# A change to a kernel

A Trainium2 kernel in Tile. Each change is traced through the code before it is run; then its result is given, and at the end why.

## The inputs

From the reference program:

~~~python
D_MODEL = 1024
BATCH = 1
SEQ = 512
DEPTH = 1
HEAD_DIM = 64
N_HEADS = D_MODEL // HEAD_DIM
DIL_HEADS = N_HEADS // 2
SB_HEADS = N_HEADS - DIL_HEADS
DIL_WIDTH = DIL_HEADS * HEAD_DIM
SB_WIDTH = SB_HEADS * HEAD_DIM
QKV_WIDTH = 3 * DIL_WIDTH + 3 * SB_WIDTH
DILATED_BRANCHES = ((128, 1), (512, 4), (2048, 16))
ROPE_DIM = HEAD_DIM // 4
ROPE_THETA = 500000.0
Q_BLOCK = 128
PEER_HEADS = 8
N_SUBKEYS = 128
N_EXPERTS = N_SUBKEYS * N_SUBKEYS
PEER_KEY_DIM = 256
PEER_TOPK = 16
TOKEN_BLOCK = 128
LN_EPS = 1e-5
DEEPNORM_ALPHA = (2.0 * DEPTH) ** 0.25
DEEPNORM_BETA = (8.0 * DEPTH) ** -0.25
kernel_name = "hybrid_dilated_stickbreak_peer_deepnorm"
_drawn_inputs = setup_inputs
def setup_inputs(seed: int = 0) -> dict:
    key = jax.random.key(seed)
    ks = jax.random.split(key, 12)
    f32 = jnp.float32
    x = jax.random.normal(ks[0], (BATCH, SEQ, D_MODEL), f32)
    col_scale = jnp.concatenate([
        jnp.ones((2 * DIL_WIDTH,), f32), jnp.full((DIL_WIDTH,), DEEPNORM_BETA, f32),
        jnp.ones((2 * SB_WIDTH,), f32), jnp.full((SB_WIDTH,), DEEPNORM_BETA, f32)])
    w_in = jax.random.normal(ks[1], (DEPTH, D_MODEL, QKV_WIDTH), f32) * (D_MODEL ** -0.5) * col_scale
    w_out = jax.random.normal(ks[2], (DEPTH, D_MODEL, D_MODEL), f32) * (D_MODEL ** -0.5) * DEEPNORM_BETA
    ln1_g = 1.0 + 0.02 * jax.random.normal(ks[3], (DEPTH, D_MODEL), f32)
    ln1_b = 0.02 * jax.random.normal(ks[4], (DEPTH, D_MODEL), f32)
    peer_wq = jax.random.normal(ks[5], (DEPTH, D_MODEL, PEER_HEADS * PEER_KEY_DIM), f32) * (D_MODEL ** -0.5)
    peer_sub_keys = jax.random.normal(ks[6], (DEPTH, PEER_HEADS, 2, N_SUBKEYS, PEER_KEY_DIM // 2), f32) \
        * ((PEER_KEY_DIM // 2) ** -0.5)
    peer_u = jax.random.normal(ks[7], (DEPTH, N_EXPERTS, D_MODEL), f32) * (D_MODEL ** -0.5)
    peer_v = jax.random.normal(ks[8], (DEPTH, N_EXPERTS, D_MODEL), f32) * DEEPNORM_BETA * (PEER_HEADS ** -0.5)
    ln2_g = 1.0 + 0.02 * jax.random.normal(ks[9], (DEPTH, D_MODEL), f32)
    ln2_b = 0.02 * jax.random.normal(ks[10], (DEPTH, D_MODEL), f32)
    return {"x": x, "w_in": w_in, "w_out": w_out, "ln1_g": ln1_g, "ln1_b": ln1_b,
            "peer_wq": peer_wq, "peer_sub_keys": peer_sub_keys, "peer_u": peer_u,
            "peer_v": peer_v, "ln2_g": ln2_g, "ln2_b": ln2_b}
def setup_inputs(seed=0):
    import zlib
    import numpy as np
    out = dict(_drawn_inputs(seed))
    spreads = {}
    factors = {}
    for name, (base, spread) in spreads.items():
        noise = np.random.default_rng([zlib.crc32(name.encode()), seed]).standard_normal(out[name].shape)
        drawn = base * np.exp(spread * noise) if base else spread * noise
        out[name] = __import__('jax').numpy.asarray(drawn.astype(out[name].dtype))
    for name, factor in factors.items():
        out[name] = (out[name] * factor).astype(out[name].dtype)
    return out
~~~

## The kernel

This version passes the check below. Parts that the changes do not touch are left out, as marked.

~~~python
from contextlib import ExitStack
from itertools import cycle
import numpy as np
import concourse.bass as bass
import concourse.tile as tile
from concourse import mybir
from concourse._compat import with_exitstack
F32 = mybir.dt.float32
F32R = mybir.dt.float32r
BF16 = mybir.dt.bfloat16
I32 = mybir.dt.int32
U32 = mybir.dt.uint32
AF = mybir.ActivationFunctionType
OP = mybir.AluOpType
AX = mybir.AxisListType
PSUM = bass.MemoryType.PSUM
P = 128
S = 512
D = 1024
KD = D // P
NT = S // P
HD = 64
NH = 8
PH = 8
TOPK = 16
NSEL = PH * TOPK
ALPHA = float(np.float32(2.0 ** 0.25))
EPS = 1e-5
NEG = -1.0e30
FMIN = -3.0e38
CUTS = [16, 8, 5, 4, 3, 2, 2, 2] + [1] * 8
OFFS = [sum(CUTS[:i]) for i in range(16)]
NCAND = sum(CUTS)
def make_consts():
    half = 8
    inv_freq = (np.float32(500000.0) ** (-np.arange(half, dtype=np.float32) * np.float32(2.0) / np.float32(16))).astype(np.float32)
    ang = np.arange(S, dtype=np.float32)[:, None] * inv_freq[None, :]
    c, s_ = np.cos(ang), np.sin(ang)
    cs = np.concatenate([c, c, -s_, s_], axis=1).astype(np.float32)
    cs = np.ascontiguousarray(cs.reshape(NT, P, 32).transpose(1, 0, 2))
    t = np.arange(P)[:, None]
    s = np.arange(P)[None, :]
    blocks = []
    for delta in range(NT - 1, -1, -1):
        d = delta * P + t - s
        mult = ((d >= 0) & (d <= 128)).astype(np.float64) + ((d >= 0) & (d % 4 == 0)) + ((d >= 0) & (d % 16 == 0))
        with np.errstate(divide="ignore"):
            blocks.append(np.where(mult > 0, -np.log(mult), -NEG))
    mask_a = np.concatenate(blocks, axis=1).astype(np.float32)
    mask_b = np.where(t < s, 0.0, NEG).astype(np.float32)
    tri = np.where(t >= s, -1.0, 0.0).astype(np.float32)
    offs = np.array(OFFS, np.float32)
    doff = np.diff(np.array([0] + OFFS, np.float32))
    iota = np.arange(16, dtype=np.float32)
    small = np.concatenate([offs, doff, iota, np.arange(P, dtype=np.float32)])
    small = np.ascontiguousarray(np.broadcast_to(small[None, :], (P, 48 + P)).astype(np.float32))
    return {"c_cs": cs, "c_maska": mask_a, "c_maskb": mask_b, "c_tri": tri, "c_small": small,
            "c_ident": np.eye(P, dtype=np.float32)}
PARTS = (0,), (1, 2, 3)
SPAN = slice(0, P), slice(P, S)
ND = S - 2 * P
GRP = 16
NG32 = ND // GRP
CG = 8
TG = 4
LEAD = 30
KT = 6
MIXB = (5, 4, 2)
PRE0 = 64
QGATH = 3
QH = 2
PRE1 = 7
GSTEP = 24
GBUF = 3
GB1, GB2, GB0 = 5, 4, 2
NG = 4 * P
GEND = P - 8
WBUF = 4
GST = 64
MAGIC = 12582912.0
PRE = 2 * P - 8
@with_exitstack
def build(ctx, nc, tc, a):
    def open_pool(stack, name, side, bufs=1, space=None):
        kw = {"space": space} if space is not None else {}
        return stack.enter_context(tc.tile_pool(name=name, bufs=bufs, side=side, **kw))
    const = open_pool(ctx, "const", "left")
    keep = open_pool(ctx, "keep", "left")
    ps_h = open_pool(ctx, "ps_h", "left", 2, PSUM)
    front = ctx.enter_context(ExitStack())
    ps_f = open_pool(front, "ps_f", "right", 1, PSUM)
    gat = open_pool(ctx, "gat", "right")
    rqs = ExitStack()
    rp = open_pool(rqs, "rp", "right")
    xsp = open_pool(rqs, "xsp", "right")
    wsp = open_pool(rqs, "wsp", "right")
    rq = open_pool(rqs, "rq", "right")
    wst = open_pool(ctx, "wst", "left", 2)
    qs = ExitStack()
    qkv = open_pool(qs, "qkv", "left")
    work = open_pool(qs, "work", "left", 2)
    qws = ExitStack()
    qw = open_pool(qws, "qw", "left")
    def high(pool, src, shape, nm, bufs=2):
        hi = pool.tile(shape, F32R, name=nm + "h", bufs=bufs)
        lo = pool.tile(shape, F32R, name=nm + "l", bufs=bufs)
        nc.scalar.activation(hi, src, AF.Copy)
        return hi, lo
    def low(src, parts):
        nc.vector.tensor_sub(parts[1], src, parts[0].bitcast(F32))
    def mm3(ps, ah, al, bh, bl, first, last, **kw):
        nc.tensor.matmul(ps, ah, bh, start=first, stop=False, **kw)
        nc.tensor.matmul(ps, ah, bl, start=False, stop=False, **kw)
        nc.tensor.matmul(ps, al, bh, start=False, stop=last, **kw)
    def wload(src, shape):
        w = wst.tile(shape, F32, name="w", bufs=WBUF)
        nc.sync.dma_start(w, src)
        parts = high(wsp, w, shape, "w")
        low(w, parts)
        return parts
    mm_banks = cycle(("m0", "m1", "m2"))
    def bank(nm):
        if nm == "mm":
            nm = next(mm_banks)
        return (ps_h if nm == "h" else ps_f).tile([P, 512], F32, name=nm, bufs=2 if nm == "h" else 1)
    def half_stats(r, st, i):
        nc.vector.bn_stats(st[:, i], r[:, i * 512:(i + 1) * 512])
    def stats_tile():
        return keep.tile([P, 2, 6], F32, name="st", bufs=4)
    def stats(st):
        s_ = stats_steps(st)
        next(s_)
        return next(s_)
    def stats_steps(st):
        mv = keep.tile([P, 2], F32, name="mv", bufs=2)
        nc.vector.bn_aggr(mv, st.rearrange("p a b -> p (a b)"))
        w = keep.tile([P, 4], F32, name="lw", bufs=2)
        nc.vector.tensor_scalar_add(w[:, 0:1], mv[:, 1:2], EPS)
        nc.scalar.activation(w[:, 1:2], w[:, 0:1], AF.Ln)
        nc.scalar.activation(w[:, 2:3], w[:, 1:2], AF.Exp, scale=-0.5)
        yield mv
        nc.vector.tensor_mul(w[:, 3:4], w[:, 2:3], w[:, 2:3])
        nc.vector.tensor_mul(w[:, 3:4], w[:, 3:4], w[:, 0:1])
        nc.vector.tensor_scalar(w[:, 3:4], w[:, 3:4], -0.5, 1.5, op0=OP.mult, op1=OP.add)
        nc.vector.tensor_mul(w[:, 2:3], w[:, 2:3], w[:, 3:4])
        yield mv, w[:, 2:3]
    def transpose4(src, nm="tr"):
        tr = bank(nm).rearrange("p (j t) -> p j t", j=4)
        for j in range(4):
            nc.tensor.transpose(tr[:, j], src[:, j * P:(j + 1) * P], ident)
        return tr
    nc.scalar.preload_act_table_set("natural_log_exp_and_others")
    ones = const.tile([P, 1], F32, name="ones")
    nc.vector.memset(ones, 1.0)
    x2 = keep.tile([P, NT, D], F32, name="x2")
    gate0 = keep.tile([P, NSEL], F32, name="gate0")
    eidx = [[keep.tile([P, NSEL // 2], I32, name=f"eidx{t}{e}") for e in range(2)] for t in range(2)]
    hg = keep.tile([P, NSEL], F32, name="hg")
    gate1 = keep.tile([P, NSEL], F32, name="gate1")
    hg1 = keep.tile([P, NSEL], F32, name="hg1")
    gd = tc.dram_tile([P, P // CG - 1, NG32 - 1, CG, GRP], F32, name="gd")
    xh = xsp.tile([P, KD, S - P], F32R, name="x2h")
    xl = xsp.tile([P, KD, S - P], F32R, name="x2l")
    x0f = xsp.tile([P, KD, P], F32, name="x0f")
    o0f = xsp.tile([P, KD, P], F32, name="o0f")
    kA = qkv.tile([P, 4, S], F32, name="kA")
    kB = qkv.tile([P, 4, S], F32, name="kB")
    qA, qB = {}, {}
    v = qkv.tile([P, NT, D], F32, name="v")
    ident = const.tile([P, P], F32, name="c_ident")
    cs = qw.tile([P, NT, 32], F32, name="c_cs")
    small = const.tile([P, 48 + P], F32, name="c_small")
    iota = small[:, 48:]
    smallb = const.tile([P, 48], BF16, name="smallb")
    def xs(tb, k):
        sl = slice((tb - 1) * P, tb * P)
        return xh[:, k, sl], xl[:, k, sl]
    def split_x(k, t):
        nc.scalar.activation(xh[:, k], t, AF.Copy)
        nc.vector.tensor_sub(xl[:, k], t, xh[:, k].bitcast(F32))
    def rotary(q, tb):
        c_ = cs[:, tb, None, :]
        t1 = qw.tile([P, NH, 16], F32, name="t1")
        t2 = qw.tile([P, NH, 16], F32, name="t2")
        nc.vector.tensor_mul(t1, q[:, :, 0:16], c_[:, :, 0:16].to_broadcast([P, NH, 16]))
        nc.vector.tensor_mul(t2[:, :, 0:8], q[:, :, 8:16], c_[:, :, 16:24].to_broadcast([P, NH, 8]))
        nc.vector.tensor_mul(t2[:, :, 8:16], q[:, :, 0:8], c_[:, :, 24:32].to_broadcast([P, NH, 8]))
        nc.vector.tensor_add(q[:, :, 0:16], t1, t2)
    def turn(q, dst):
        tr = bank("tr").rearrange("p (j t) -> p j t", j=4)
        for j in range(4):
            nc.tensor.transpose(tr[:, j], q[:, 2 * j:2 * j + 2].rearrange("p h d -> p (h d)"), ident)
        nc.scalar.activation(dst, tr, AF.Copy)
    GROUPS = ("rot", kA, 1.0), ("tok", 0, 1.0), ("rot", qA, -0.125), ("t", kB, 1.0), ("tok", 512, 1.0), ("t", qB, 0.125)
    def target(g, pair):
        dst = GROUPS[g][1]
        if isinstance(dst, dict):
            dst[pair] = qkv.tile([P, 4, len(PARTS[pair]) * P], F32, name=f"q{'AB'[dst is qB]}{pair}")
            return dst[pair]
        return dst if isinstance(dst, int) else dst[:, :, SPAN[pair]]
    def place_tok(tb, kind, dst, scale, ps):
        if kind == "tok":
            nc.scalar.activation(v[:, tb, dst:dst + 512], ps, AF.Copy)
            return
        q = qw.tile([P, NH, HD], F32, name="q", bufs=2)
        nc.scalar.activation(q.rearrange("p h d -> p (h d)"), ps, AF.Copy, scale=scale)
        if kind == "rot":
            rotary(q, tb)
        turn(q, dst)
    def project_block0():
        for g, (kind, _, scale) in enumerate(GROUPS):
            dst = target(g, 0)
            ps = bank("mm")
            wd, kn = (256, 4) if kind == "t" else (512, 2)
            for i in range(4):
                ch, kq = (i // 2, i % 2) if kind == "t" else (0, i)
                w = wst.tile([P, kn, wd], F32, name="w", bufs=WBUF)
# ... lines 218 to 233 left out
    def project_in():
        tbs = PARTS[1]
        n = len(tbs)
        for g, (kind, _, scale) in enumerate(GROUPS):
# ... lines 238 to 240 left out
            for i in range(4):
                ch, kq = (i // 2, i % 2) if kind == "t" else (0, i)
                if g == 0:
                    for k in range(2):
                        t = qw.tile([P, 3 * P], F32, name="xt", bufs=2)
                        nc.sync.dma_start(t, a["xT"][:, 2 * kq + k, P:])
                        split_x(2 * kq + k, t)
                wh, wl = wload(a["w_in"][g, i].rearrange("p (k c) -> p k c", k=kn), [P, kn, wd])
                if kind == "t" and kq == 0:
                    pst = [bank("mm") for _ in range(2)]
                for k in range(kn):
# ... lines 252 to 259 left out
                    if k < kn - 1:
                        yield
                if kind == "t" and kq == 1:
                    for j in range(2):
                        nc.scalar.activation(dst[:, 2 * ch + j], pst[j][:, :n * P], AF.Copy, scale=scale)
# ... lines 265 to 268 left out
    def group(tb):
        st = {"po": bank("h")}
        for n_ in ("nm", "z", "rz"):
            st[n_] = work.tile([P, NH], F32, name=n_, bufs=3)
        return st
    def head_a(tb, h, st, tag):
        n = (tb + 1) * P
        rows = slice((h % 2) * 64, (h % 2) * 64 + 64)
        ps = bank(tag)
        nc.tensor.matmul(ps[:, :n], qA[tb > 0][rows, h // 2, max(tb - 1, 0) * P:max(tb, 1) * P], kA[rows, h // 2, :n], start=True, stop=True)
        yield
        s_ = work.tile([P, 512], F32, name="su", bufs=5)
        nc.vector.tensor_tensor_reduce(s_[:, :n], ps[:, :n], maska[:, (3 - tb) * P:], 1.0, 3.0e38,
                                       op0=OP.add, op1=OP.min, accum_out=st["nm"][:, h:h + 1])
        yield
        nc.scalar.activation(s_[:, :n], s_[:, :n], AF.Exp, bias=st["nm"][:, h:h + 1], scale=-1.0, accum_out=st["z"][:, h:h + 1])
# ... lines 285 to 298 left out
    def head_b(tb, h, st, tag):
# ... lines 300 to 302 left out
        for kb in range(tb + 1):
            nc.tensor.matmul(ps[:, kb], kB[rows, h // 2, kb * P:(kb + 1) * P], qB[tb > 0][rows, h // 2, max(tb - 1, 0) * P:max(tb, 1) * P],
                             start=kb == 0, stop=False, skip_group_check=True)
        nc.tensor.matmul(ps[:, tb], identb, maskb, start=False, stop=True, skip_group_check=True)
        yield
        zf = ps.rearrange("p b t -> p (b t)")[:, :n]
        u = work.tile([P, 512], F32, name="su", bufs=5)
# ... lines 310 to 312 left out
        yield
        nc.vector.scalar_tensor_tensor(u[:, :n], zf, 0.0, u[:, :n], op0=OP.max, op1=OP.add)
        yield
        nc.tensor.matmul(zf, tri, u[:, :n], start=False, stop=tb == 0, skip_group_check=True)
# ... lines 317 to 321 left out
        at = u.rearrange("p (b t) -> p b t", b=4)
# ... lines 323 to 325 left out
    def close_a(st):
        o = work.tile([P, 512], F32, name="o", bufs=3)
        nc.vector.reciprocal(st["rz"], st["z"])
        nc.vector.tensor_mul(o.rearrange("p (h d) -> p h d", h=NH), st["po"].rearrange("p (h d) -> p h d", h=NH), st["rz"][:, :, None].to_broadcast([P, NH, HD]))
        return o
    def close_b(st):
        o = work.tile([P, 512], F32, name="o", bufs=3)
        nc.scalar.activation(o, st["po"], AF.Copy)
        return o
    def heads(tb, done, one, close, k0):
        st = group(tb)
        for h in range(NH):
            for _ in one(tb, h, st, next(tags)):
                pass
            yield
        done.append((close(st), tb, k0))
    def heads_a(tb, done):
        return heads(tb, done, head_a, close_a, 0)
    def heads_b(tb, done):
        return heads(tb, done, head_b, close_b, 4)
    def xcol(tb, ks):
        return x1[:, ks] if tb == 1 else xf[:, ks, (tb - 2) * P:(tb - 1) * P]
    def place(done):
        for o, tb, k0 in done:
            tr = transpose4(o)
            if tb:
                nc.scalar.activation(xcol(tb, slice(k0, k0 + 4)), tr, AF.Copy)
                continue
            nc.scalar.activation(o0f[:, k0:k0 + 4], tr, AF.Copy)
        done.clear()
    def epilogue(kind, tb, st):
        o = (close_a if kind == "a" else close_b)(st)
        yield
        place([(o, tb, 0 if kind == "a" else 4)])
        yield
    def attend_a(tb):
        done = []
        yield from heads_a(tb, done)
        place(done)
    def attend_b(tb):
        done = []
        yield from heads_b(tb, done)
        place(done)
    def x0(ks):
        return x0f[:, ks]
    def until(main, side, ratio):
        n = 0
        for _ in main:
            n += 1
            while n >= ratio:
                n -= ratio
                next(side, None)
    def chain(*steps):
        for s_ in steps:
            yield from s_
    def run(*steps):
        ratio = steps[-1] if isinstance(steps[-1], tuple) else (1,) * len(steps)
        for _ in mix(*steps[:len(ratio)], ratio):
            pass
    def mix(*steps):
        ratio = steps[-1]
        live = [(s_, r) for s_, r in zip(steps, ratio)]
        while live:
            for s_, r in list(live):
                for _ in range(r):
                    if next(s_, s_) is s_:
                        live.remove((s_, r))
                        break
                    yield
    def head(steps, n):
        for _ in range(n):
            if next(steps, steps) is steps:
                return
            yield
    sts = {}
    top, topi = {}, {}
    def add_out(tb, c, ps):
        sl = slice(c * 512, (c + 1) * 512)
        nc.vector.scalar_tensor_tensor(x2[:, tb, sl], x2[:, tb, sl], ALPHA, ps, op0=OP.mult, op1=OP.add)
        if c == 0:
            sts[tb] = stats_tile()
        half_stats(x2[:, tb], sts[tb], c)
    def wraw(src, shape):
        w = wst.tile(shape, F32, name="w", bufs=WBUF)
        nc.sync.dma_start(w, src)
        return w
    def project_first():
        for c in range(2):
            ps = bank("h")
            for kq in range(4):
                w = wraw(a["w_out"][c, kq], [P, 2, 512])
                for k in range(2):
                    kk = 2 * kq + k
                    nc.tensor.matmul(ps, o0f[:, kk], w[:, k], start=kk == 0, stop=kk == KD - 1)
                yield
            add_out(0, c, ps)
    wo, ln1 = {}, []
    def load_out():
        for c in range(2):
            for kq in range(4):
                wo[c, kq] = wop.tile([P, 2, 512], F32, name=f"wo{c}{kq}")
                nc.scalar.dma_start(wo[c, kq], a["w_out"][c, kq])
                yield
        for n in ("ln1_g", "ln1_b"):
            ln1.append(wop.tile([P, D], F32, name=n))
            nc.scalar.dma_start(ln1[-1], a[n].to_broadcast([P, D]))
            yield
    def project_out(tb):
        for c in range(2):
            ps = bank(("m2", "tr")[c])
            for kq in range(4):
                for k in range(2):
                    kk = 2 * kq + k
                    nc.tensor.matmul(ps, xcol(tb, kk), wo[c, kq][:, k], start=kk == 0, stop=kk == KD - 1)
                yield
            if c == 0:
                yield
            add_out(tb, c, ps)
    def normalize(tb):
        t = [] if tb == 0 else ln1
        if tb == 0:
            for n in ("ln1_g", "ln1_b"):
                t.append(wst.tile([P, D], F32, name="w", bufs=WBUF))
# ... lines 449 to 461 left out
        for g in range(2):
            tr = transpose4(r[:, g * 512:(g + 1) * 512], "a" if g and tb == 0 else "tr")
            ks = slice(4 * g, 4 * g + 4)
            if tb:
# ... lines 466 to 469 left out
    def topk16(tb, i, sc):
        for _ in topk_ops(tb, i, sc):
            pass
    def topk_ops(tb, i, sc):
        s2 = rq.tile([P, P], F32, name="s2", bufs=3)
        nc.vector.max(top[tb][:, i, 0:8], sc)
        yield
        nc.vector.max_index(topi[tb][:, i, 0:8], top[tb][:, i, 0:8], sc)
        yield
        nc.vector.match_replace(s2, top[tb][:, i, 0:8], sc, FMIN)
        yield
        nc.vector.max(top[tb][:, i, 8:16], s2)
        yield
        nc.vector.max_index(topi[tb][:, i, 8:16], top[tb][:, i, 8:16], s2)
        yield
    def keys(c):
        skT = rq.tile([P, 2, P], F32, name="skT", bufs=2)
        nc.sync.dma_start(skT, a["skT"][:, 2 * c:2 * c + 2])
        return skT
    def tops(tbs):
        for tb in tbs:
            p = r1 if tb == 1 else rp
            top[tb] = p.tile([P, 16, 16], F32, name=f"top{tb}")
            topi[tb] = p.tile([P, 16, 16], U32, name=f"topi{tb}")
    def query_first():
        tops((0,))
        ws = [wraw(a["peer_wq"][:, 0, kh], [P, 4, 256]) for kh in range(2)]
        for c in range(8):
            skT = keys(c)
            sc = rq.tile([P, 3, P], F32, name="sc", bufs=2)
            for j in range(2):
# ... lines 501 to 504 left out
                qT = rq.tile([P, 3 * P], F32, name="qT", bufs=2)[:, :P]
# ... lines 506 to 515 left out
    def load_q(c):
        if c < 8:
            for kh in range(2):
                wqt[c, kh] = wq.tile([P, 4, 256], F32, name="wq", bufs=4)
                nc.sync.dma_start(wqt[c, kh], a["peer_wq"][:, c, kh])
            skt[c] = keys(c)
    def q_mm(it, tbs):
        c, j = it // 2, it % 2
        if it not in qps:
            qps[it] = bank("ab"[j])[:, :3 * P]
        fresh = 1 in tbs
        for kk in range(KD):
            w = wqt[c, kk // 4][:, kk % 4, j * P:(j + 1) * P]
            if fresh:
                nc.tensor.matmul(qps[it][:, :P], w, x1[:, kk], start=kk == 0, stop=kk == KD - 1, skip_group_check=True)
            lo, hi = max(tbs[0], 2), tbs[-1] + 1
            nc.tensor.matmul(qps[it][:, (lo - 1) * P:(hi - 1) * P], w, xf[:, kk, (lo - 2) * P:(hi - 2) * P], start=False, stop=kk == KD - 1, skip_group_check=True)
    def q_copy(it):
        qts[it] = rq.tile([P, 3 * P], F32, name="qT", bufs=2)
        nc.scalar.activation(qts[it], qps.pop(it), AF.Copy)
    def q_scores(it):
        qT, skT = qts.pop(it), skt[it // 2]
        psc = bank(("m0", "m1")[it % 2])[:, :3 * P]
        for t in range(3):
            sl = slice(t * P, (t + 1) * P)
            nc.tensor.matmul(psc[:, sl], qT[:, sl], skT[:, it % 2], start=True, stop=True)
        scs[it] = rq.tile([P, 3, P], F32, name="sc", bufs=3)
        nc.scalar.activation(scs[it].rearrange("p t n -> p (t n)"), psc, AF.Copy)
    def route_steps(tb, h0=0, n=PH):
        hs = slice(h0, h0 + n)
        ks = slice(h0 * 16, (h0 + n) * 16)
        NK = n * 16
        def rt(shape, nm, dt=F32):
            return rq.tile(shape, dt, name=nm, bufs=1)
# ... lines 550 to 562 left out
        def best_ops(h):
            c2 = rq.tile([P, NCAND], F32, name="c2", bufs=2)
            nc.vector.max(best[:, h, 0:8], cand[:, h])
            yield
            nc.vector.max_index(posu[:, h, 0:8], best[:, h, 0:8], cand[:, h])
            yield
            nc.vector.match_replace(c2, best[:, h, 0:8], cand[:, h], FMIN)
            yield
            nc.vector.max(best[:, h, 8:16], c2)
            yield
            nc.vector.max_index(posu[:, h, 8:16], best[:, h, 8:16], c2)
            yield
# ... lines 575 to 596 left out
        HS = H2 * 16
        big = [P, H2, 16, 16]
        for e in range(n // H2):
# ... lines 600 to 603 left out
            ge = (rq if tb else wst).tile([P, HS, 16], F32, name="w", bufs=1 if tb else WBUF)
# ... lines 605 to 638 left out
        s1 = rp.tile([P, P], BF16, name="s1", bufs=2)
        sg = rp.tile([P, 2, P], F32, name="sg", bufs=2)
# ... lines 641 to 644 left out
    def load_x2():
        for tb in range(NT):
            nc.sync.dma_start(x2[:, tb], a["x"][tb * P:(tb + 1) * P])
            yield
    gus = {}
    yg = []
    g2 = []
    sets = (gate0, hg), (gate1, hg1)
    ge = []
    def gather(n):
        tb, kind, j = n // (2 * P), n // P % 2, n % P
        u = ge[0].tile([P, D], F32, name="ge", bufs=GB0) if ge and n % (GB1 + GB0) >= GB1 and n < PRE0 - 3 else gat.tile([P, D], F32, name="g", bufs=GB1) if not g2 or n % (GB1 + GB2) < GB1 else g2[0].tile([P, D], F32, name="g2", bufs=GB2)
        nc.gpsimd.indirect_dma_start(out=u, out_offset=None, in_=a["peer_v" if kind else "peer_u"],
                                     in_offset=bass.IndirectOffsetOnAxis(ap=eidx[tb][j // 64][:, j % 64:j % 64 + 1], axis=0))
        return u
    def gather_use(n, u):
# ... lines 661 to 670 left out
            nc.vector.tensor_mul(hs, hs, gate_)
        if j == 1:
            nc.vector.tensor_scalar_mul(yg[0], u, hs[:, j:j + 1])
        else:
            acc = (x, yg[0])[j % 2]
            nc.vector.scalar_tensor_tensor(acc, u, hs[:, j:j + 1], acc, op0=OP.mult, op1=OP.add)
        if kind and j == P - 1:
            nc.vector.tensor_add(x, x, yg[0])
    done = issued = 0
    limit = 0
    def gathers(n):
        nonlocal done, issued
        while done < n:
            ahead_ = GB1 + (GB2 if g2 else GB0 if ge else 0)
            while issued < min(done + ahead_ - 1, limit):
                gus[issued] = gather(issued)
                issued += 1
            gather_use(done, gus.pop(done))
            done += 1
            yield
    pb = project_block0()
    run(head(pb, 12))
    def wcl(name, shape):
        t = work.tile(shape, F32, name=name, bufs=1)
        nc.gpsimd.dma_start(t, a[name])
        return t
    maska = wcl("c_maska", [P, NT * P])
    tri = wcl("c_tri", [P, P])
    maskbf = work.tile([P, 512], F32, name="su", bufs=5)[:, :P]
    nc.gpsimd.dma_start(maskbf, a["c_maskb"])
    identb = work.tile([P, P], BF16, name="identb", bufs=1)
    nc.vector.tensor_copy(identb, ident)
    nc.vector.tensor_copy(smallb, small[:, :48])
    maskb = work.tile([P, P], BF16, name="maskb", bufs=1)
    nc.vector.tensor_copy(maskb, maskbf)
    mones = work.tile([P, P], F32, name="mones", bufs=1)
    nc.vector.memset(mones, -1.0)
    us, usp, gls, vs, vsp, acts, gts, gate = {}, {}, {}, {}, {}, {}, {}, {}
    steps = [(tb, t) for tb in (2, 3) for t in range(0, P, TG)]
    NS = len(steps)
    hot1, hot, hot2, gps, stages = {}, {}, {}, {}, {}
    def one_hot_b(s):
        if s < NS:
            tb, t = steps[s]
            hot1[s] = gb.tile([P, P, TG], BF16, name="o1b", bufs=GBUF)
            nc.vector.tensor_tensor(hot1[s], gate[tb][0][:, None, t:t + TG].to_broadcast([P, P, TG]), iob, op=OP.is_equal)
    def one_hot_2(s):
        if s < NS:
            tb, t = steps[s]
            hot2[s] = gb.tile([P, TG, P], F32, name="o2")
            nc.vector.tensor_tensor(hot2[s], gate[tb][1][:, 0, t:t + TG, None].to_broadcast([P, TG, P]),
                                    iota[:, None, :].to_broadcast([P, TG, P]), op=OP.is_equal)
    def gated(s):
        if s < NS:
            tb, t = steps[s]
            o1b = hot1.pop(s)
            hot[s] = gb.tile([P, TG, P], F32, name="o1", bufs=GBUF)
            for j in range(TG):
                nc.scalar.activation(hot[s][:, j], o1b[:, :, j], AF.Copy, scale=gate[tb][1][:, 1, t + j:t + j + 1])
    def g_mm(s):
        o1, o2 = hot.pop(s), hot2.pop(s)
        gps[s] = bank(("a", "b", "mm", "mm", "mm")[s % 5])
        for j in range(TG):
            nc.tensor.matmul(gps[s][:, j * P:(j + 1) * P], o2[:, j], o1[:, j], start=True, stop=True)
    def g_out(s):
        gi, t0 = s * TG // GRP, s * TG % GRP
        if t0 == 0:
            stages[0] = stg.tile([P, P, GRP], F32, name="stage") if gi < NG32 - 1 else glast
        nc.scalar.activation(stages[0][:, :, t0:t0 + TG], gps.pop(s).rearrange("p (j i) -> p i j", j=TG), AF.Copy)
        if t0 + TG == GRP and gi < NG32 - 1:
            for i, e in ((CG, GST), (GST, P)):
                nc.sync.dma_start(gd[:, i // CG - 1:e // CG - 1, gi], stages[0][:, i:e].rearrange("p (g c) t -> p g c t", c=CG))
            nc.scalar.activation(gts[0][:, gi], stages[0][:, :CG], AF.Copy)
    def load_u(c):
        if c < P:
            us[c] = wst.tile([P, KD, P], F32, name="w", bufs=WBUF)
            nc.sync.dma_start(us[c], a["uT"][c])
    def gelu(c, ps):
        if c % 2 == 0:
            gls[c // 2] = up.tile([P, 2, ND], F32, name="gl", bufs=LEAD // 2 + 2)
        nc.scalar.activation(gls[c // 2][:, c % 2], ps[:, :ND], AF.Gelu)
    hps = {}
    def h_part(c, k0, k1):
        if k0 == 0:
            hps[c] = ps_h.tile([P, 512], F32, name="h", bufs=2)
        for k in range(k0, k1):
            nc.tensor.matmul(hps[c][:, :ND], us[c][:, k], xf[:, k], start=k == 0, stop=k == KD - 1)
        if k1 == KD:
            del us[c]
    def h_mm(c):
        if c < P:
            h_part(c, 0, KD)
            gelu(c, hps.pop(c))
    ahead = iter([(c, k) for c in range(LEAD) for k in range(KD)])
    def run_ahead(n):
        out = None
        for _ in range(n):
            nxt_ = next(ahead, None)
            if nxt_ is None:
                break
            c, k = nxt_
            if c == k == 0:
                for i in range(3):
                    load_u(i)
            if k == 0:
                load_u(c + 3)
                if c and c - 1 in hps:
                    out = c - 1
            h_part(c, k, k + 1)
        if out is not None:
            gelu(out, hps.pop(out))
    tags = cycle("ab")
    proj = project_in()
    run(pb, attend_a(0), load_x2(), (3, 2, 1))
    tags = cycle(("a", "b", "mm", "mm", "mm"))
    run(attend_b(0))
    run(project_first())
    tags = cycle("ab")
    norm = normalize(0)
    next(norm)
    run(head(proj, 3))
    run(norm)
    first = query_first()
    run(head(first, 4))
    run(first, route_steps(0, 0, 4), (1, 6))
    rest = []
    limit = PRE0 + GB1 - 1
    ges = ExitStack()
    ge.append(open_pool(ges, "ge", "right"))
    early = gathers(PRE0)
    until(mix(route_steps(0, 4, 4), head(early, PRE1), (2, 1)), proj, 1)
    run(head(early, 12), head(proj, 8), (3, 2))
    run(early, proj, chain(heads_a(1, rest), heads_a(2, rest)), MIXB)
    qws.close()
    ges.close()
    ge.clear()
    rqs.close()
    xf = open_pool(ctx, "xfp", "right").tile([P, KD, 2 * P], F32, name="xf")
    g2.append(open_pool(ctx, "g2", "right"))
    yg.append(g2[0].tile([P, D], F32, name="yg"))
    r1 = open_pool(ctx, "r1", "right")
    rp = open_pool(rqs, "rp", "right")
    wqs = ExitStack()
    x1 = open_pool(wqs, "x1p", "right").tile([P, KD, P], F32, name="x1")
    wos = ExitStack()
    wop = open_pool(wos, "wop", "right")
    limit = 2 * P
    gs = gathers(NG)
    place(rest)
    def load_g(c):
        if c < P and c % CG == 0:
            gts[c // CG] = gtp.tile([P, NG32 - 1, CG, GRP], F32, name="gt")
            if c:
                nc.sync.dma_start(gts[c // CG], gd[:, c // CG - 1])
    def plain(c):
        return P - LEAD <= c < P - KT and c // 2 % 3 == 2
    def load_v(c):
        if c >= P:
            return
        vs[c] = wst.tile([P, D], F32, name="w", bufs=WBUF) if plain(c) else vq.tile([P, D], F32, name="v", bufs=3)
        nc.sync.dma_start(vs[c], a["peer_v"][c * P:(c + 1) * P])
    with tc.manual_schedule():
        def take(n):
            for _ in head(gs, n):
                pass
        tasks = [(kind, tb, h) for kind, tb, h in
                 [("a", 3, 0), ("a", 3, 1)] + [x_ for g_ in range(4) for x_ in (("b", 1, 2 * g_), ("b", 1, 2 * g_ + 1), ("a", 3, g_ + 2))]
                 + [("a", 3, 6), ("a", 3, 7)] + [("b", tb, h) for tb in (2, 3) for h in range(NH)]]
        NTASK = len(tasks)
        live, sts_, after = {}, {}, []
        fill = iter(())
        lo_ = load_out()
        for i in range(-1, NTASK + 2):
            def go(j):
                if 0 <= j < NTASK:
                    next(live[j])
            next(lo_, None)
            new = i + 1 < NTASK
            if new:
                kind, tb, h = tasks[i + 1]
                if h == 0:
                    sts_[kind, tb] = group(tb)
                live[i + 1] = (head_a if kind == "a" else head_b)(tb, h, sts_[kind, tb], ("a", "b", "m0", "m1")[(i + 1) % 4])
                go(i + 1)
            go(i)
            for g_ in list(after):
                if next(g_, g_) is g_:
                    after.remove(g_)
            if new:
                go(i + 1)
            next(fill, None)
            go(i - 1)
            go(i - 1)
            take(3 if i >= 24 else 2 if i >= 14 else i % 4 > 0)
            next(fill, None)
            if i >= 2:
                go(i - 2)
                kind, tb, h = tasks[i - 2]
                if h == NH - 1:
                    after.append(epilogue(kind, tb, sts_[kind, tb]))
            if (fill_at := {16: 1, 28: 2}.get(i)):
                fill = chain(fill, project_out(fill_at), normalize(fill_at))
        for g_ in after:
            for _ in g_:
                take(2)
        for _ in fill:
            pass
        qs.close()
        up = open_pool(ctx, "up", "left")
        qls = ExitStack()
        wq = open_pool(qls, "wq", "left")
        rq = open_pool(qls, "rq", "left")
        tops(PARTS[1])
        load_q(0)
        for _ in project_out(3):
            take(1)
        norm = normalize(3)
        next(norm)
        take(1)
        next(norm)
        q_mm(0, (1, 2))
        q_mm(1, (1, 2))
        take(1)
        run(norm)
        wos.close()
        for it in range(18):
            if it < 16:
                if it % 2 == 0:
                    load_q(it // 2 + 1)
                q_mm(it, (3,) if it < 2 else (1, 2, 3))
                q_copy(it)
            if 1 <= it <= 16:
                q_scores(it - 1)
            if it >= 2:
                ops = [topk_ops(tb, it - 2, scs[it - 2][:, t]) for t, tb in enumerate(PARTS[1])]
                for r in range(5):
                    for o_ in ops:
                        next(o_)
                    if r < QGATH:
                        take(1)
            else:
                take(2)
            run_ahead(QH)
        qls.close()
        wqs.close()
        glast = open_pool(ctx, "gls", "left").tile([P, P, GRP], F32, name="glast")
        gtp = open_pool(ctx, "gtp", "left", 2)
        stg = open_pool(ctx, "stg", "left", 2)
        rq = open_pool(rqs, "rq", "right")
        gb = open_pool(rqs, "gb", "right", 2)
        iob = gb.tile([P, P, TG], BF16, name="iob", bufs=1)
        nc.vector.tensor_copy(iob, iota[:, :, None].to_broadcast([P, P, TG]))
        load_g(0)
        for i, _ in enumerate(route_steps(2)):
            if i < 9:
                run_ahead(KD)
            if i % 3 == 1:
                take(1)
        run_ahead(KD)
        run_ahead(KD)
        take(3)
        one_hot_b(0)
        one_hot_b(1)
        gated(0)
        one_hot_2(0)
        third, late = route_steps(3), route_steps(1)
        vq = open_pool(ctx, "vq", "left", 2)
        for n in range(3):
            load_v(n)
        for s in range(NS):
            one_hot_b(s + 2)
            gated(s + 1)
            one_hot_2(s + 1)
            if next(third, third) is third:
                if s % 2 == 0 or next(late, late) is late:
                    run(head(gs, 1))
            g_mm(s)
            if s:
                g_out(s - 1)
            run_ahead(1 + (s % 2 == 0))
        run(late)
        limit = NG
        g_out(NS - 1)
        rqs.close()
        vp = open_pool(ctx, "vp", "left", 2)
        def split_v(c, part=3):
            if plain(c):
                if part & 2:
                    vsp[c] = vs.pop(c), None
            elif c < P:
                if part & 1:
                    k = c % 3 if c >= P - 9 else 0
                    if k:
                        pool, nm, n = ((gat, "g", GB1), (g2[0], "g2", GB2))[k - 1]
                        vsp[c] = [pool.tile([P, D], F32R, name=nm, bufs=n) for _ in range(2)]
                    else:
                        vsp[c] = [vp.tile([P, D], F32R, name="v" + s_, bufs=3) for s_ in "hl"]
                    nc.scalar.activation(vsp[c][0], vs[c], AF.Copy)
                if part & 2:
                    low(vs.pop(c), vsp[c])
        for c, k in ahead:
            if k == 0:
                load_u(c + 3)
            h_part(c, k, KD)
            if c - 1 in hps:
                gelu(c - 1, hps.pop(c - 1))
            for _ in range(KD - 1 - k):
                next(ahead)
            for _ in head(gs, 3):
                pass
        gelu(LEAD - 1, hps.pop(LEAD - 1))
        split_v(0)
        front.close()
        ps_y = open_pool(ctx, "ps_y", "right", 1, PSUM)
        yps = [[ps_y.tile([P, 512], F32, name=f"y{t}{h}") for h in range(2)] for t in range(2)]
        def act_prep(c, n, part=3):
            if part & 1:
                gl = gls[c // 2][:, c % 2:c % 2 + n]
                g4 = gl.rearrange("p n (a b) -> p n a b", b=GRP)
                nc.vector.tensor_mul(g4[:, :, :-1], g4[:, :, :-1], gts[c // CG][:, :, c % CG:c % CG + n].rearrange("p a n b -> p n a b"))
                nc.vector.tensor_mul(gl[:, :, ND - GRP:], gl[:, :, ND - GRP:], glast[:, c:c + n])
                if plain(c):
                    for i in range(n):
                        acts[c + i] = gl[:, i], None
                    return
                if c >= P - 12:
                    ah, al = (up.tile([P, 2, ND], F32R, name="gl", bufs=LEAD // 2 + 2) for _ in range(2))
                else:
                    hl = vp.tile([P, 2, 2 * ND], F32R, name="a", bufs=2)
                    ah, al = hl[:, :, :ND], hl[:, :, ND:]
                nc.scalar.activation(ah, gl, AF.Copy)
                for i in range(n):
                    acts[c + i] = ah[:, i], al[:, i]
                pre_a[c] = ah, al, gl
            if part & 2 and not plain(c):
                ah, al, gl = pre_a.pop(c)
                nc.vector.tensor_sub(al, gl, ah.bitcast(F32))
        def y_mm(t, c, halves=(0, 1)):
            ah, al = (x_ if x_ is None else x_[:, t * P:(t + 1) * P] for x_ in acts[c])
            vh, vl = vsp[c]
            terms = ((ah, vh),) if plain(c) else ((ah, vh), (ah, vl), (al, vh))
            for n, (s_, w_) in enumerate(terms):
                for hf in halves:
                    nc.tensor.matmul(yps[t][hf], s_, w_[:, hf * 512:(hf + 1) * 512],
                                     start=c == 0 and n == 0, stop=c == P - 1 and n == len(terms) - 1)
        def final(tb):
            sls = [slice(hf * 512, (hf + 1) * 512) for hf in range(2)]
            st = stats_tile()
            if tb < 2:
                y = x2[:, tb]
                for hf in range(2):
                    half_stats(y, st, hf)
                yield
            else:
                y = wst.tile([P, D], F32, name="w", bufs=WBUF)
                for hf, sl in enumerate(sls):
                    nc.vector.scalar_tensor_tensor(y[:, sl], x2[:, tb, sl], ALPHA, yps[tb - 2][hf], op0=OP.mult, op1=OP.add)
                    half_stats(y, st, hf)
                    yield
            mv, rs = stats(st)
            yield
            for sl in sls:
                nc.vector.scalar_tensor_tensor(y[:, sl], y[:, sl], mv[:, 0:1], ln2[0][:, sl], op0=OP.subtract, op1=OP.mult)
                nc.vector.scalar_tensor_tensor(y[:, sl], y[:, sl], rs, ln2[1][:, sl], op0=OP.mult, op1=OP.add)
                (nc.gpsimd if tb < 2 else nc.sync).dma_start(a["out"][tb * P:(tb + 1) * P, sl], y[:, sl])
                yield
        pre_a = {}
        act_prep(0, 2)
        todo2 = iter(())
        def spent(b, e):
            return 0.16 * (e - b) + 0.84 * max(0, min(e, P - LEAD) - b)
        pre = done
        nxt = {"v": 1, "a": 2, "l": 3}
        def upto(kind, last, use):
            now = list(range(nxt[kind], min(last, P - 1) + 1))
            nxt[kind] += len(now)
            for c in now:
                use(c)
            return now
        def upto_a(last):
            now = []
            while nxt["a"] <= min(last, P - 1):
                c = nxt["a"]
                n = 2
                nxt["a"] += n
                act_prep(c, n, 1)
                now.append((c, n))
            return now
        def split_all(c):
            ext = max(0, c - (P - 11))
            nv = upto("v", min(c + 5, c + 1 + (c > P - LEAD) + ext), lambda k: split_v(k, 1))
            na = upto_a(c + 1 + max(0, ext - 1))
            for k in nv:
                split_v(k, 2)
            for k in na:
                act_prep(*k, 2)
        for c in range(P - KT):
            split_all(c)
            goal = min(NG, pre - (-(NG - pre) * spent(0, c) // spent(0, GEND)))
            if done < goal:
                for _ in gathers(int(goal)):
                    pass
                if done == NG:
                    todo2 = chain(todo2, final(1))
            next(todo2, None)
            h_mm(c + LEAD)
            for t in range(2):
                y_mm(t, c)
            load_u(c + LEAD + 3)
            load_g(c + 4)
            upto("l", nxt["v"] + 2, load_v)
            if c == P - LEAD:
                nc.scalar.preload_act_table_set("natural_log_exp_and_others")
                todo2 = final(0)
                ln2 = []
                both = stg.tile([P, P, GRP], F32, name="stage").rearrange("p (k a) b -> p k (a b)", k=2)
                for i, n in enumerate(("ln2_g", "ln2_b")):
                    ln2.append(both[:, i])
                    nc.sync.dma_start(ln2[-1], a[n].to_broadcast([P, D]))
        upto("l", P, load_v)
        for c in range(P - KT, P):
            split_all(c)
        run(todo2)
        for t in range(2):
            for hfs in ((0, 1),) if t == 0 else ((0,), (1,)):
                for c in range(P - KT, P):
                    y_mm(t, c, hfs)
            run(final(t + 2))
def by_tile(w, g):
    if g in (3, 4):
        return w.reshape(2, 4, P, 2, 256).transpose(3, 0, 2, 1, 4).reshape(4, P, 1024)
    return w.reshape(4, 2, P, 512).transpose(0, 2, 1, 3).reshape(4, P, 1024)
def layout(inputs):
    f = {k: np.asarray(v) for k, v in inputs.items()}
    x = f["x"].reshape(S, D)
    arr = {
        "x": x,
        "xT": x.T.reshape(KD, P, S).transpose(1, 0, 2),
        "w_in": np.stack([by_tile(f["w_in"].reshape(D, 6, 512)[:, g], g) for g in (1, 2, 0, 4, 5, 3)]),
        "w_out": f["w_out"].reshape(4, 2, P, 2, 512).transpose(3, 0, 2, 1, 4),
        "peer_wq": f["peer_wq"].reshape(2, 4, P, 8, 256).transpose(2, 3, 0, 1, 4),
        "skT": f["peer_sub_keys"].reshape(16, P, P).transpose(2, 0, 1),
        "peer_u": f["peer_u"].reshape(P * P, D),
        "peer_v": f["peer_v"].reshape(P * P, D),
        "uT": f["peer_u"].reshape(P, P, KD, P).transpose(0, 3, 2, 1),
    }
    for n in ("ln1_g", "ln1_b", "ln2_g", "ln2_b"):
        arr[n] = f[n].reshape(1, D)
    arr.update(make_consts())
    return {k: np.ascontiguousarray(v) for k, v in arr.items()}
def kernel(**inputs):
    import concourse.bacc as bacc
    from concourse.bass_utils import run_bass_kernel_spmd
    nc = bacc.Bacc("TRN2", target_bir_lowering=False, num_devices=1)
    arrays = layout(inputs)
    aps = {n: nc.dram_tensor(n, v.shape, mybir.dt.from_np(v.dtype), kind="ExternalInput").ap() for n, v in arrays.items()}
    aps["out"] = nc.dram_tensor("out", (S, D), F32, kind="ExternalOutput").ap()
    with tile.TileContext(nc) as tc:
        build(nc, tc, aps)
    r = run_bass_kernel_spmd(nc, [arrays], core_ids=[0])
    return r.results[0]["out"].reshape(1, S, D)
~~~

## The check

Each version is built for the chip and then run in the instruction-level simulator with its race detector on. The run must end, and the outputs must be finite and agree with the reference within bounds. A version can fail by a data race, a semaphore race, a deadlock, NaN or inf, wrong values, a read of memory that it has not written, or a refusal by the build. The simulator fills memory that was never written with NaN and refuses most reads of bytes that still belong to an earlier tile. Tile gives a tile its slot at its first write; tiles of one tag take their slots in the order in which the code first writes them, while other ready work may be reordered; a deadlock over slots is found when the kernel is built. The race detector takes semaphore waits and drains, with what follows from them, as order. Queue order serves between TensorE's matmuls and transposes, except in the row-tile case below; on another engine it does not order a compute instruction's write after an earlier compute instruction's read, whatever the distance. It also counts as data races, when nothing orders them, two engines on one PSUM bank and 32-partition quadrant, reads included; two matmuls from different row tiles of one tiling mode into one bank and quadrant; and two Pool instructions in which different Q7 cores both read or both write the same 16 partitions, the cores being counted from each operand's start partition. A wait on an engine's compute instruction covers its earlier compute instructions. Most reads of SBUF or PSUM bytes last written under another tensor's name are refused, padding included.

## Change 1, to the kernel above

~~~diff
--- before.py
+++ after.py
@@ -63,7 +63,7 @@
 NG32 = ND // GRP
 CG = 8
 TG = 4
-LEAD = 30
+LEAD = 36
 KT = 6
 MIXB = (5, 4, 2)
 PRE0 = 64
@@ -808,7 +808,8 @@
     xf = open_pool(ctx, "xfp", "right").tile([P, KD, 2 * P], F32, name="xf")
     g2.append(open_pool(ctx, "g2", "right"))
     yg.append(g2[0].tile([P, D], F32, name="yg"))
-    r1 = open_pool(ctx, "r1", "right")
+    r1s = ExitStack()
+    r1 = open_pool(r1s, "r1", "right")
     rp = open_pool(rqs, "rp", "right")
     wqs = ExitStack()
     x1 = open_pool(wqs, "x1p", "right").tile([P, KD, P], F32, name="x1")
@@ -819,11 +820,11 @@
     place(rest)
     def load_g(c):
         if c < P and c % CG == 0:
-            gts[c // CG] = gtp.tile([P, NG32 - 1, CG, GRP], F32, name="gt")
+            gts[c // CG] = gtp[c // CG % 2].tile([P, NG32 - 1, CG, GRP], F32, name="gt")
             if c:
                 nc.sync.dma_start(gts[c // CG], gd[:, c // CG - 1])
     def plain(c):
-        return P - LEAD <= c < P - KT and c // 2 % 3 == 2
+        return P - LEAD <= c < P - KT and c // 2 % 2 == 1
     def load_v(c):
         if c >= P:
             return
@@ -914,7 +915,7 @@
         qls.close()
         wqs.close()
         glast = open_pool(ctx, "gls", "left").tile([P, P, GRP], F32, name="glast")
-        gtp = open_pool(ctx, "gtp", "left", 2)
+        gtp = {0: open_pool(ctx, "gt0", "left")}
         stg = open_pool(ctx, "stg", "left", 2)
         rq = open_pool(rqs, "rq", "right")
         gb = open_pool(rqs, "gb", "right", 2)
@@ -922,7 +923,7 @@
         nc.vector.tensor_copy(iob, iota[:, :, None].to_broadcast([P, P, TG]))
         load_g(0)
         for i, _ in enumerate(route_steps(2)):
-            if i < 9:
+            if i < 13 or i in (17, 19):
                 run_ahead(KD)
             if i % 3 == 1:
                 take(1)
@@ -952,6 +953,8 @@
         limit = NG
         g_out(NS - 1)
         rqs.close()
+        r1s.close()
+        gtp[1] = open_pool(ctx, "gt1", "left")
         vp = open_pool(ctx, "vp", "left", 2)
         def split_v(c, part=3):
             if plain(c):
@@ -1038,7 +1041,7 @@
         act_prep(0, 2)
         todo2 = iter(())
         def spent(b, e):
-            return 0.16 * (e - b) + 0.84 * max(0, min(e, P - LEAD) - b)
+            return 0.5 * (e - b) + 0.5 * max(0, min(e, P - LEAD) - b)
         pre = done
         nxt = {"v": 1, "a": 2, "l": 3}
         def upto(kind, last, use):
~~~

### Trace

1. The diff in order.
 - `LEAD` 30 to 36: tag `gl` in `up` gets `LEAD // 2 + 2` slots (17 to 20), `ahead` covers 36 blocks, and `P - LEAD` moves from 98 to 92.
 - `r1` moves into its own stack `r1s`.
 - `gtp` becomes two single-slot pools, indexed by `c // CG % 2`.
 - `plain` takes every odd pair (`% 2 == 1`), so more `vs` tiles go to `wst` tag `w`.
 - `run_ahead(KD)` runs for `i < 13 or i in (17, 19)`.
 - `r1s.close()`, then `gt1`, opened before `vp`.
 - `spent` weights 0.16/0.84 become 0.5/0.5, which changes the pace of the gathers that use tags `g` (5 slots) and `g2` (4 slots).

2. Are `r1` and its stack legal? On the right, `rqs` (`rp`, `rq`, `gb`) lies above `r1` and closes just before `r1s`. `r1` holds `top1` and `topi1`, whose printed user `route_steps(1)` ends at `run(late)`. Order and lifetime hold on the printed lines.

3. Space in the last phase, in bytes per partition.
 - Left: const 32+512+704+96 = 1344; keep 16384+512+1024+512+512+512+256+64+64 = 19840; wst 16384; up 20*2048 = 40960; gls 8192; gt0 15*8*16*4 = 7680; stg 16384; vq 12288; gt1 7680; vp 24576+8192 = 32768. Sum 163520.
 - Right: gat 20480; xf 8192; g2 16384+4096 = 20480. Sum 49152.
 - Total 212672 against about 208 KiB (about 212,800), so about 150 bytes remain among the visible tiles. The growth of 6144 less 2048 from `r1` matches. `gather_use` is partly left out, so an extra tile there cannot be excluded.
 - While `gb` is open the change is +6144 - 7680 = -1536, which is less than before. The query phase grows by 6144: visible left 106176, visible right 102912, sum 209088, which fits.

4. The two `gt` slots. Group 0 goes to gt0 before the gate loop. `load_g(8)` comes at c=4, after gt1 opens. `load_g(16)` comes at c=12 into gt0, whose last reader `act_prep(6)` was issued long before. Group 15 is odd and goes to gt1. The rotation equals that of two slots.

5. `ahead` by hand. There are 36*8 = 288 steps. The query loop takes 36, the route loop 15*8 = 120 if it yields 20 times, two more calls 16, and the gate loop 32*2+32 = 96. That is 268, leaving c=33 from k=4, then 34 and 35: three trips of the closing loop. `load_u(c + 3)` reuses the slot of block c-1, whose matmuls are already issued. The last gelu is 35 = LEAD-1. If the partly left out `route_steps` yields fewer times, but at least 13, up to two more trips follow.

6. `gl` slots. Trip c (even) allocates pair c/2+18 and reuses pair c/2-2, whose `act_prep` and, if plain, `y_mm` are issued. From c=116 the extra pairs reuse pairs 44 and up, all spent. Only 118 and 119 are plain at or above 116, as before.

7. Plain tiles in `wst`. v94 is loaded at c=90 into the slot of us[124], read at c=88; v98 at c=93 into that of us[126], read at c=90; v102 at c=97 into that of v94, read at c=94. Each later one reuses the one eight blocks back. `final(2)` and `final(3)` then take the slots of v114 and v115. This closes.

8. Do the gathers end before their slots are taken? `split_v` uses, for c >= 119, `((gat, "g", GB1), (g2[0], "g2", GB2))[k - 1]` with k = c % 3. So 121, 124 and 127 go to `g`, and 122 and 125 go to `g2`, two tiles each.
 - `split_all(118)` has ext 1 and reaches min(123, 121): 120, 121.
 - `split_all(119)` has ext 2 and reaches 123: 122, 123.
 - `split_all(120)` has ext 3 and reaches 125: 124, 125.
 - Each comes before the `gathers(int(goal))` of its own trip.

9. The value of `pre`. Until `limit = NG`, `issued` stays at or below 256, and `gus.pop(done)` needs an issued entry, so `done` is at most 256. After that only the closing loop draws, 3 per trip: three trips give at most 265, five give 271. Hence NG - pre is at least 247, or 241.

10. The pace. spent(0,120) = 60+46 = 106. What remains after trip c is the floor of (NG - pre)*0.5*(120-c)/106.
 - First trips, with pre=265: c=0 gives goal 265, c=1 gives 265+ceil(2.33) = 268.
 - c=92: ceil(247*92/106) = 215, goal 480.
 - c=117: floor(3.49) = 3 remain, done 509.
 - c=118: floor(2.33) = 2, done 510.
 - c=119: floor(1.165) = 1, done 511.
 - With 241 the last is floor(1.137) = 1; with a smaller `pre` it is 1 or more.
 - The old weights give 247*0.16/101.52 = 0.39 at c=119, which is 0 remaining.

11. Which slots are held? n % 9 < 5 selects `g`. 504 to 508 are in `g`; 509, 510 and 511 have remainders 5, 6 and 7 and are in `g2`, preceded there by 503. Block 121 in `g` takes the slots of 504 and 505, which are used. Block 122 in `g2` takes those of 503 and 509; with done 510 at that point, this just closes.

12. Block 125 at `split_all(120)`. The `g2` tiles wanted are vh122, vl122, vh125, vl125 and gather 511: five for four slots. vh122 and vl122 stay live until `y_mm(t, 122, ...)` in the closing loop. vh125 takes the slot of 510. vl125 is first written by `low(vs.pop(c), vsp[c])`, a VectorE `tensor_sub`, and needs the slot of 511. That slot is freed only by `gather_use(511)`, whose printed `scalar_tensor_tensor` on VectorE reads `u`, and it is emitted later in trip 120, after the subtraction.

13. Can the later instruction overtake? All of this is inside `with tc.manual_schedule()`, where the code interleaves by hand. The Trainium skill page on PSUM calls the VectorE queue strict FIFO, so if the written order is kept, the subtraction waits on an instruction queued behind it. Whether the builder would move ready work here is not shown, and that is the main doubt.

14. Weighing. Pools, `gt`, `gl`, `wst` and the read-ahead close; the space sum leaves about 150 visible bytes, a lesser risk. The firm finding is the slower end of the gathers, which leaves gather 511 unused when block 125 wants the fourth `g2` slot, for every reachable `pre`. The forecast is a slot deadlock, found at the build.

Verdict before the run: it deadlocks (chance of passing: 14 in 100).

### Result

The version deadlocked.

~~~text
DeadlockException: Deadlock detected!
Tile g2_11554 (needed by I-11562, InstTensorTensor from kernel.py::110) is waiting for a slot of tag 'g2' (without tag= or offset=, a tile's tag is its name) of pool 'g2' (bufs=4); all of that tag's slots are held by g2_11447, g2_11527, g2_11528, g2_11553.
If the tiles on a line above must be live at the same time, raise bufs= for their tag or give some of them another tag.
  line 1131, in kernel: with tile.TileContext(nc) as tc:
~~~

## Trying a fix

Step 12 found it. `g2_11554` is vl125, needed by the `tensor_sub` in `low`; `g2_11447` is gather 511, `g2_11527` and `g2_11528` are block 122's pair, `g2_11553` is vh125. Gather 511 must be used by trip 119; moving `GEND` keeps the new `spent` weights.

~~~diff
--- before.py
+++ after.py
@@ -75,5 +75,5 @@
 GB1, GB2, GB0 = 5, 4, 2
 NG = 4 * P
-GEND = P - 8
+GEND = P - 9
 WBUF = 4
 GST = 64
~~~

spent(0,119) is 105.5, so trip 119 sets goal to 512 exactly; with pre 265, trips 117 and 118 leave 2 and 1. Blocks 122 and 125 then take the slots of 503, 509, 510 and 511. Block 127 in `g` follows `y_mm` of 121. No tile is added, so about 150 visible bytes remain. The risks are left-out lines and a fault or race hidden by the build's stop. Chance of passing: 85 in 100.

The patched version passed the check.

The run confirms that the build finds slots and the check passes; it was not run on a chip. The patch cures the fault and gives up one trip of the slower pace. Which numbered tile is gather 511 or belongs to blocks 122 and 125 is inferred from `split_v` and the creation order, not printed in the message. The roughly 150 bytes remain a count of visible tiles only.

## Why change 1 failed

The rule that decides the case is the build's: a tile of a full tag waits until an earlier tile's last use, and here that use, in `gather_use(511)`, is written after the waiting subtraction on the same engine, VectorE, inside `tc.manual_schedule()`, which keeps the written order.

The original weights in `spent` leave 0.16/101.52 of the remaining gathers after trip 119. Even for all 512 that is 0.81 of one, hence none, so every `g2` gather was used before `split_all(120)`.

On a chip. The build stops while the instructions are being ordered, so no program exists and nothing reaches a chip.

The trace in hindsight. The forecast was right. Steps 8 to 12 decided it, and they hold. Step 10's formula for what remains holds only from c = 92 on; before that, (106 - c)/106 of the gathers remain, and its figures for c=0 and c=1 agree with this. The result settles step 13's doubt: no reordering moved `gather_use(511)` ahead of the subtraction. It also bounds what step 9 left open, if the stop is at block 125: block 122 then got both its tiles at `split_all(119)`, so at most two gathers remained after trip 118, and NG - pre was below 318. Step 9's 265 and 271 are upper limits, and step 5's count of yields in `route_steps` rested on left-out lines; neither changes the verdict. The patched version keeps all the pools and the read-ahead of the change and passes, so the space of step 3 sufficed and the build's stop hid no second fault that the check finds.

To carry over. When a change slows a paced stream whose tiles share a tag with later tiles, compute how many items remain at each trip where the later tiles are first written, and compare with the slots still held. Here the one gather left after trip 119, the last before `GEND`, decided it.
